# Reordering of the spatial-gate bias preparation among the Pool and Activation streams at the start of the layer-0 gating loop, with two unused module names removed

A Trainium2 kernel in raw Bass, reviewed for correctness before it was run.

## The reference

~~~python
import math
import jax, jax.numpy as jnp
from jax import lax
import numpy as np
D_MODEL = 1024
BATCH = 1
SEQ = 1024
DEPTH = 2
CHUNK = 64
HEAD_DIM = 64
N_HEADS = D_MODEL // HEAD_DIM
A_BLOCK = 128
A_GROUP_CH = 128
A_WIDTH = D_MODEL
A_GROUPS = A_WIDTH // A_GROUP_CH
B_HEADS = N_HEADS
IDX_HEADS = 8
IDX_DIM = 64
TOPK_MAX = 256
Q_BLOCK = 128
C_HEADS = N_HEADS
C_KV_HEADS = N_HEADS // 8
WINDOW = 128
WINDOW_CHUNKS = WINDOW // CHUNK
N_BUCKETS = 32
MAX_DISTANCE = 128
D_FF = 4 * D_MODEL
EPS = 1e-6
N_EVEN = (DEPTH + 1) // 2
N_ODD = DEPTH // 2
EVEN_IN_WIDTHS = (A_WIDTH, A_WIDTH, B_HEADS * HEAD_DIM, HEAD_DIM, HEAD_DIM,
                  IDX_HEADS * IDX_DIM, IDX_DIM, IDX_HEADS)
EVEN_OUT_WIDTH = A_WIDTH + B_HEADS * HEAD_DIM
ODD_IN_WIDTH = C_HEADS * HEAD_DIM + 2 * C_KV_HEADS * HEAD_DIM
kernel_name = "hybrid_streaming_gmlp_dsa_swa_block"
def rms_norm(x, g):
    xf = x.astype(jnp.float32)
    y = xf * lax.rsqrt(jnp.mean(xf * xf, axis=-1, keepdims=True) + EPS)
    return (y * g.astype(jnp.float32)).astype(x.dtype)
def layer_norm(x, g, b):
    xf = x.astype(jnp.float32)
    mu = jnp.mean(xf, axis=-1, keepdims=True)
    var = jnp.mean(jnp.square(xf - mu), axis=-1, keepdims=True)
    y = (xf - mu) * lax.rsqrt(var + EPS)
    return (y * g.astype(jnp.float32) + b.astype(jnp.float32)).astype(x.dtype)
def rel_bucket(rel):
    nb = N_BUCKETS // 2
    max_exact = nb // 2
    ret = jnp.where(rel > 0, nb, 0)
    n = jnp.abs(rel)
    nf = jnp.maximum(n, 1).astype(jnp.float32)
    large = max_exact + (jnp.log(nf / max_exact) / math.log(MAX_DISTANCE / max_exact)
                         * (nb - max_exact)).astype(jnp.int32)
    large = jnp.minimum(large, nb - 1)
    return ret + jnp.where(n < max_exact, n, large)
def gmlp_spatial_gate(u, v, w_s, b_s, ln_g, ln_b):
    bsz, s_len, _ = u.shape
    v = layer_norm(v, ln_g, ln_b)
    vb = v.reshape(bsz, s_len // A_BLOCK, A_BLOCK, A_GROUPS, A_GROUP_CH)
    pos = jnp.arange(A_BLOCK)
    mask = (pos[None, :] // CHUNK) <= (pos[:, None] // CHUNK)
    w = jnp.where(mask[None], w_s, 0)
    sv = jnp.einsum('gts,bnsgc->bntgc', w, vb) + b_s.T[None, None, :, :, None]
    return u * sv.reshape(bsz, s_len, A_WIDTH)
def dsa_attention(q, k, v, iq, ik, iw, rel_bias):
    bsz, s_len = q.shape[:2]
    topk = min(TOPK_MAX, s_len // 4)
    nb = s_len // Q_BLOCK
    key_chunk = jnp.arange(s_len) // CHUNK
    iw = iw * (IDX_HEADS ** -0.5 * IDX_DIM ** -0.5)
    def to_blocks(a):
        return jnp.moveaxis(a.reshape(bsz, nb, Q_BLOCK, *a.shape[2:]), 1, 0)
    def block(args):
        qb, iqb, iwb, start = args
        tpos = start + jnp.arange(Q_BLOCK)
        sc = jax.nn.relu(jnp.einsum('bthd,bsd->bths', iqb, ik))
        score = jnp.einsum('bth,bths->bts', iwb, sc).astype(jnp.float32)
        admissible = key_chunk[None, :] <= (tpos // CHUNK)[:, None]
        score = jnp.where(admissible[None], score, -jnp.inf)
        vals, sel = lax.top_k(score, topk)
        valid = jnp.isfinite(vals)
        ks = jax.vmap(lambda a, i: a[i])(k, sel)
        vs = jax.vmap(lambda a, i: a[i])(v, sel)
        logits = jnp.einsum('bthd,btkd->bhtk', qb, ks).astype(jnp.float32) * HEAD_DIM ** -0.5
        bias = rel_bias[rel_bucket(sel - tpos[None, :, None])]
        logits = logits + jnp.moveaxis(bias, -1, 1).astype(jnp.float32)
        logits = jnp.where(valid[:, None], logits, -jnp.inf)
        p = jax.nn.softmax(logits, axis=-1).astype(vs.dtype)
        return jnp.einsum('bhtk,btkd->bthd', p, vs)
    starts = jnp.arange(nb, dtype=jnp.int32) * Q_BLOCK
    out = lax.map(block, (to_blocks(q), to_blocks(iq), to_blocks(iw), starts))
    return jnp.moveaxis(out, 0, 1).reshape(bsz, s_len, B_HEADS * HEAD_DIM)
def swa_sink_attention(q, k, v, sinks, rel_bias):
    bsz, s_len = q.shape[:2]
    nc = s_len // CHUNK
    grp = C_HEADS // C_KV_HEADS
    band_w = WINDOW_CHUNKS * CHUNK
    qb = q.reshape(bsz, nc, CHUNK, C_KV_HEADS, grp, HEAD_DIM)
    def band(a):
        ac = a.reshape(bsz, nc, CHUNK, C_KV_HEADS, HEAD_DIM)
        padded = jnp.pad(ac, ((0, 0), (WINDOW_CHUNKS - 1, 0), (0, 0), (0, 0), (0, 0)))
        return jnp.concatenate([padded[:, j:j + nc] for j in range(WINDOW_CHUNKS)], axis=2)
    kb, vb = band(k), band(v)
    qpos = jnp.arange(CHUNK)
    kpos = jnp.arange(band_w) - (WINDOW_CHUNKS - 1) * CHUNK
    bias = rel_bias[rel_bucket(kpos[None, :] - qpos[:, None])]
    bias = jnp.moveaxis(bias, -1, 0).reshape(C_KV_HEADS, grp, CHUNK, band_w).astype(jnp.float32)
    kvalid = (jnp.arange(nc)[:, None] * CHUNK + kpos[None, :]) >= 0
    logits = jnp.einsum('bnqkgd,bnskd->bnkgqs', qb, kb).astype(jnp.float32) * HEAD_DIM ** -0.5
    logits = logits + bias[None, None]
    logits = jnp.where(kvalid[None, :, None, None, None, :], logits, -jnp.inf)
    sink = jnp.broadcast_to(sinks.reshape(C_KV_HEADS, grp)[None, None, :, :, None, None].astype(jnp.float32),
                            logits.shape[:-1] + (1,))
    p = jax.nn.softmax(jnp.concatenate([logits, sink], axis=-1), axis=-1)[..., :-1].astype(vb.dtype)
    out = jnp.einsum('bnkgqs,bnskd->bnqkgd', p, vb)
    return out.reshape(bsz, s_len, C_HEADS * HEAD_DIM)
def even_mixer(xn, w_in, w_out, w_s, b_s, ln_g, ln_b, rel_bias):
    bsz, s_len, _ = xn.shape
    proj = xn @ w_in
    splits = np.cumsum(EVEN_IN_WIDTHS)[:-1].tolist()
    a_u, a_v, b_q, b_k, b_v, i_q, i_k, i_w = jnp.split(proj, splits, axis=-1)
    a_out = gmlp_spatial_gate(jax.nn.gelu(a_u, approximate=False), jax.nn.gelu(a_v, approximate=False),
                              w_s, b_s, ln_g, ln_b)
    b_out = dsa_attention(b_q.reshape(bsz, s_len, B_HEADS, HEAD_DIM), b_k, b_v,
                          i_q.reshape(bsz, s_len, IDX_HEADS, IDX_DIM), i_k, i_w, rel_bias)
    return jnp.concatenate([a_out, b_out], axis=-1) @ w_out
def odd_mixer(xn, w_in, w_out, sinks, rel_bias):
    bsz, s_len, _ = xn.shape
    proj = xn @ w_in
    qw = C_HEADS * HEAD_DIM
    kw = C_KV_HEADS * HEAD_DIM
    q, k, v = jnp.split(proj, [qw, qw + kw], axis=-1)
    out = swa_sink_attention(q.reshape(bsz, s_len, C_HEADS, HEAD_DIM),
                             k.reshape(bsz, s_len, C_KV_HEADS, HEAD_DIM),
                             v.reshape(bsz, s_len, C_KV_HEADS, HEAD_DIM), sinks, rel_bias)
    return out @ w_out
def sqrelu_mlp(xn, w1, w2):
    return jnp.square(jax.nn.relu(xn @ w1)) @ w2
def setup_inputs(seed: int = 0) -> dict:
    key = jax.random.key(seed)
    ks = jax.random.split(key, 16)
    f32 = jnp.float32
    nrm = lambda k, shape, scale: jax.random.normal(k, shape, f32) * scale
    return {
        "x": nrm(ks[0], (BATCH, SEQ, D_MODEL), 1.0),
        "rel_bias": nrm(ks[1], (N_BUCKETS, N_HEADS), 0.5),
        "norm_g": 1.0 + nrm(ks[2], (DEPTH, 4, D_MODEL), 0.05),
        "ffn_w1": nrm(ks[3], (DEPTH, D_MODEL, D_FF), D_MODEL ** -0.5),
        "ffn_w2": nrm(ks[4], (DEPTH, D_FF, D_MODEL), D_FF ** -0.5),
        "ab_w_in": nrm(ks[5], (N_EVEN, D_MODEL, sum(EVEN_IN_WIDTHS)), D_MODEL ** -0.5),
        "ab_w_out": nrm(ks[6], (N_EVEN, EVEN_OUT_WIDTH, D_MODEL), EVEN_OUT_WIDTH ** -0.5),
        "a_w_s": nrm(ks[7], (N_EVEN, A_GROUPS, A_BLOCK, A_BLOCK), A_BLOCK ** -0.5),
        "a_b_s": 1.0 + nrm(ks[8], (N_EVEN, A_GROUPS, A_BLOCK), 0.01),
        "a_ln_g": 1.0 + nrm(ks[9], (N_EVEN, A_WIDTH), 0.05),
        "a_ln_b": nrm(ks[10], (N_EVEN, A_WIDTH), 0.02),
        "c_w_in": nrm(ks[11], (N_ODD, D_MODEL, ODD_IN_WIDTH), D_MODEL ** -0.5),
        "c_w_out": nrm(ks[12], (N_ODD, C_HEADS * HEAD_DIM, D_MODEL), (C_HEADS * HEAD_DIM) ** -0.5),
        "c_sinks": nrm(ks[13], (N_ODD, C_HEADS), 1.0),
    }
def reference(x, rel_bias, norm_g, ffn_w1, ffn_w2, ab_w_in, ab_w_out, a_w_s, a_b_s,
              a_ln_g, a_ln_b, c_w_in, c_w_out, c_sinks):
    h = x
    for i in range(DEPTH):
        j = i // 2
        g = norm_g[i]
        xn = rms_norm(h, g[0])
        if i % 2 == 0:
            mix = even_mixer(xn, ab_w_in[j], ab_w_out[j], a_w_s[j], a_b_s[j], a_ln_g[j], a_ln_b[j], rel_bias)
        else:
            mix = odd_mixer(xn, c_w_in[j], c_w_out[j], c_sinks[j], rel_bias)
        h = h + rms_norm(mix, g[1])
        f = sqrelu_mlp(rms_norm(h, g[2]), ffn_w1[i], ffn_w2[i])
        h = h + rms_norm(f, g[3])
    return h
_drawn_inputs = setup_inputs
def setup_inputs(seed=0):
    import zlib
    import numpy as np
    out = dict(_drawn_inputs(seed))
    spreads = {}
    factors = {}
    for name, (base, spread) in spreads.items():
        noise = np.random.default_rng([zlib.crc32(name.encode()), seed]).standard_normal(out[name].shape)
        drawn = base * np.exp(spread * noise) if base else spread * noise
        out[name] = __import__('jax').numpy.asarray(drawn.astype(out[name].dtype))
    for name, factor in factors.items():
        out[name] = (out[name] * factor).astype(out[name].dtype)
    return out
~~~

## The kernel before

This version passed the check below.

Parts that the change does not touch are left out, as marked.

~~~python
import math
import numpy as np
import concourse.bass as bass
from concourse import mybir
F32 = mybir.dt.float32
F32R = mybir.dt.float32r
ALU = mybir.AluOpType
ACT = mybir.ActivationFunctionType
AX = mybir.AxisListType
P = 128
T = 1024
D = 1024
FF = 4 * D
HD = 64
HEADS = 16
IDX_HEADS = 8
TOPK = 256
CHUNK = 64
NB = T // P
KT = D // P
GROUPS = 8
HG = 4
EPS = 1e-6
COL_U, COL_V, COL_Q, COL_K, COL_IQ = 0, 1024, 2048, 3072, 3200
COL_IKW = 3656
IKW0 = 56
REL_SPAN = 384
BASE_KB = 16512
NEG_OUT = -1.0e38
NEG_SEL = -3.0e38
MASKED = 1.0e30
FAR = 1.0e38
N_P0 = 6
T_AV = N_P0
T_Q = T_AV + 8
T_U = T_Q + 8
T_O0 = T_U + 8
T_F0 = T_O0 + 16
T_P1 = T_F0 + 64
T_O1 = T_P1 + 10
T_F1 = T_O1 + 8
T_END = T_F1 + 64
LOOK = 3
A_N0 = 0
A_P0 = A_N0 + 16
A_SM = A_P0 + 12
A_Q = A_SM + 6
A_U = A_Q + 16
A_N1 = A_U + 16
A_F0 = A_N1 + 16
A_N2 = A_F0 + 64
A_P1 = A_N2 + 16
A_SM1 = A_P1 + 20
A_N3 = A_SM1 + 2
A_F1 = A_N3 + 16
B_AV = 0
B_SV = B_AV + 32
B_O0 = B_SV + 16
B_F0 = B_O0 + 128
B_O1 = B_F0 + 256
B_F1 = B_O1 + 64
B_END = B_F1 + 256
A_NORM = [A_N0, A_N1, A_N2, A_N3]
B_DONE = [0, B_F0, B_O1, B_F1, B_END]
SCORES = [(b + e, h) for b in range(2, NB, 2) for h in range(IDX_HEADS) for e in range(2)]
KEYS0 = [b + 1 for b in range(NB)]
KEYS1 = [min(2, b + 1) for b in range(NB)]
C_TOT0 = HG * sum(KEYS0)
C_IT1 = sum(KEYS1)
POOL_H = 6
EXP_LAG = [1, 1]
LEAD = [1, 1]
CREDIT = 8
def mask_off(b):
    return P * (b * (b + 1) // 2)
def program(nc, x, rel_bias, norm_g, gain_cols, w1, w2, w_in, w_out, w_s, b_s, ln_g, ln_b,
            c_in, c_out, sinks, ident_c, onehot_c, out):
    def at(name, shape, dt, off):
        return nc.alloc_sbuf_tensor_at(name, shape, dt, offset=BASE_KB + off)
    K = 1024
    used = [0]
    def const(name, shape, dt=F32):
        size = int(np.prod(shape[1:])) * 4
        o = used[0]
        used[0] += (size + 31) // 32 * 32
        assert used[0] <= 8 * K, used[0]
        return at(name, shape, dt, o)
    gb = const("gain_rows", [P, 1024])
    ident = const("ident", [P, P])
    gcol = const("gain_cols", [P, 4, KT])
    ones = const("ones", [P, P])
    ones_r = const("ones_r", [33, P], F32R)
    epst = const("eps", [P, 1])
    epsq = const("eps_quarter", [P, 1])
    iwk = const("index_weights", [P, NB, IDX_HEADS])
    gsum = const("gelu_sums", [P, NB, 4])
    gs2 = const("gelu_sums2", [P, NB, 2])
    negmu = const("neg_mean", [P, NB])
    sqv = const("sq_dev", [P, NB])
    sdv = const("std_v", [P, NB])
    rsv = const("rstd_v", [P, NB])
    nmr = const("neg_mean_rstd", [P, NB])
    ssa = const("sumsq_a", [P, NB])
    sda = const("std_a", [P, NB])
    rsa = const("rstd_a", [P, NB])
    ssb = const("sumsq_b", [P, NB])
    sdb = const("std_b", [P, NB])
    rsb = const("rstd_b", [P, NB])
    nw1 = const("newton1", [P, NB])
    nw2 = const("newton2", [P, NB])
    m8 = const("max8", [P, 2, 8])
    mx = const("row_min", [P, 2, 2, 4])
    nmx = const("row_min_all", [P, 2, 4])
    sinkb = const("sink_rows", [P, HEADS])
    nsink = const("neg_sinks", [P, HEADS])
    esk = const("sink_exp", [P, 2, 4])
    snk = const("sink_less_max", [P, 2, 4])
    rsum = const("prob_sums", [P, 2, 4])
    rinv = const("prob_inv", [P, 2, 4])
    relb = const("rel_bias_sb", [32, HEADS])
    wraw = at("w_raw", [P, 4, 1024], F32, 8 * K)
    whl = at("w_split", [P, 4, 2, 1024], F32R, 24 * K)
    XT0 = 56 * K
    D0 = 120 * K
    xt = at("xn_T", [P, 2, KT, T], F32R, XT0)
    hid = at("hidden", [P, 4, 2, T], F32R, D0)
    hf = at("h_or_xn", [P, NB, D], F32, D0)
    acc = at("acc", [P, NB, D], F32, D0 + 32 * K)
    rl2 = at("relu_h", [P, 2, 512], F32, D0 + 64 * K)
    sq2 = at("sq_h", [P, 2, 512], F32, D0 + 68 * K)
    hres = at("h_in", [P, 4, D], F32, D0 + 64 * K)
    junk = at("junk", [P, 1024], F32, D0 + 80 * K)
    masks = at("masks", [P, mask_off(NB)], F32, D0)
    iq2 = at("iq_split", [P, IDX_HEADS, T], F32R, D0 + 18 * K)
    ik2 = at("ik_split", [P, 2, T], F32R, D0 + 50 * K)
    rl = at("relu_scores", [P, 2, T], F32, D0 + 58 * K)
    vT = at("v_T", [HD, T], F32, D0 + 58 * K)
    iwT = at("iw_T", [8, T], F32, D0 + 62 * K)
    k2st = at("k_stage", [P, 2, T], F32R, D0 + 66 * K)
# ... lines 140 to 145 left out
    gv = at("gelu_v", [P, NB, D], F32, D0 + 30 * K)
    bs2 = at("b_s_split", [33, T], F32R, D0 + 26 * K)
    vln = at("v_ln_split", [P, 2, NB, P], F32R, D0 + 62 * K)
    gu = at("gate_u", [P, T], F32, D0 + 70 * K)
# ... lines 150 to 161 left out
    ohl = at("attn_out_split", [HD, 2, 2, 512], F32R, D0 + 52 * K)
    bsraw = at("b_s_rows", [33, T], F32, D0 + 74 * K)
    qst1 = at("q_tile1", [P, 4, 4, P], F32R, XT0 + 48 * K)
    q2eo1 = at("q_split1", [P, 2, 2, 512], F32R, D0 + 76 * K)
# ... lines 166 to 169 left out
    ps = nc.alloc_psum_tensor("ps", [P, 8, 512], F32)
    hd = nc.dram_tensor("h_scratch", (T, D), F32, kind="Internal").ap()
    q2d = nc.dram_tensor("q_scratch", (HG * NB, P, 4, P), F32, kind="Internal").ap()
    catd = nc.dram_tensor("cat_scratch", (16, P, 2, T), F32, kind="Internal").ap()
    k2d = nc.dram_tensor("k_scratch", (P, 2, T), F32, kind="Internal").ap()
    vd = nc.dram_tensor("v_scratch", (P, 2, NB, HD), F32, kind="Internal").ap()
    lined = nc.dram_tensor("line_scratch", (2, HEADS, P, REL_SPAN), F32, kind="Internal").ap()
    cat_heads = catd.rearrange("k (e d) l t -> d (k e) l t", d=HD)
    def S(name):
        return nc.alloc_semaphore(name)
    passed = {nc.vector.engine: S("passed_v"), nc.gpsimd.engine: S("passed_p"), nc.tensor.engine: S("passed_t")}
    w_raw = [S(f"w_raw{i}") for i in range(4)]
    w_hi, w_lo = S("w_hi"), S("w_lo")
    a_full, a_free = S("a_full"), S("a_free")
    b_full, b_free = S("b_full"), S("b_free")
    a_hi = S("a_hi")
    c_ld, ws_ld, oh_ld = S("c_ld"), S("ws_ld"), S("oh_ld")
    bs_ld = S("bs_ld")
    setup = S("setup")
    h_ld = [S(f"h_ld{t}") for t in range(NB)]
# ... lines 190 to 199 left out
    q_hi, q_lo = S("q_hi"), S("q_lo")
    q_sp = [S("q_spill0"), S("q_spill1")]
    g_v, ln_mu, ln_sq, ln_nm, ln_ok = S("g_v"), S("ln_mu"), S("ln_sq"), S("ln_nm"), S("ln_ok")
    lg_ld = [S(f"lg_ld{i}") for i in range(4)]
    vl_f, vl_hi, vl_lo = S("vl_f"), S("vl_hi"), S("vl_lo")
    ao_f, ao_hi, ao_lo, ao_sp = S("ao_f"), S("ao_hi"), S("ao_lo"), S("ao_spill")
    ws_ok, bsr_ok = S("ws_ok"), S("bs_ok")
    bs_hi = S("bs_hi")
    at_ld, at_ld0 = S("bias_ld"), S("bias_ld_first")
    at_set = S("attn_set")
# ... lines 210 to 220 left out
    def tile_done(n):
        if n < T_AV:
            return a_full, A_P0 + 2 * (n + 1)
        if n < T_Q:
            return b_full, B_AV + 8 * ((n - T_AV) // 2 + 1)
        if n < T_U:
            return a_full, A_Q + 2 * (n - T_Q + 1)
        if n < T_O0:
            return a_full, A_U + 2 * (n - T_U + 1)
        if n < T_F0:
            return b_full, B_O0 + 16 * ((n - T_O0) // 2 + 1)
# ... lines 232 to 242 left out
    def split_hi(act, n0, i=0, steps=(8, 32)):
# ... lines 244 to 246 left out
        if n0 >= 4:
            sem, count = tile_done(n0 - 4)
            act.wait_ge(sem, count + i * (steps[0] if sem is a_full else steps[1]))
        nc.scalar.activation(whl[:, n0 % 4, 0, :], wraw[:, n0 % 4, :], ACT.Copy).then_inc(w_hi, 1)
    def split_lo(pool, n0, i=0):
        if n0 >= T_END:
            return
        pool.wait_ge(w_hi, n0 + 1 + 8 * i)
        nc.gpsimd.tensor_tensor(whl[:, n0 % 4, 1, :], wraw[:, n0 % 4, :],
                                whl[:, n0 % 4, 0, :].bitcast(F32), ALU.subtract).then_inc(w_lo, 1)
    w1v = w1.rearrange("l (k p) c -> l p k c", p=P)
    w2v = w2.rearrange("l (k p) c -> l k p c", p=P)
    inv = w_in.rearrange("(k p) c -> p k c", p=P)
    cinv = c_in.rearrange("(k p) c -> p k c", p=P)
    def load_tile(sp, n0, src, i=0):
        if n0 >= 4:
            sp.wait_ge(w_lo, n0 - 3 + 8 * i)
        dst = wraw[:, n0 % 4, :]
        if len(src.shape) == 3:
            dst = dst.rearrange("p (k m) -> p k m", k=KT)
        sp.dma_start(dst, src).then_inc(w_raw[n0 % 4], 16)
    def tile_src(n):
# ... lines 269 to 271 left out
        if n < T_Q:
            return inv[:, :, COL_V + P * (n - T_AV):COL_V + P * (n - T_AV + 1)]
        if n < T_U:
            return inv[:, :, COL_Q + P * (n - T_Q):COL_Q + P * (n - T_Q + 1)]
        if n < T_O0:
            return inv[:, :, COL_U + P * (n - T_U):COL_U + P * (n - T_U + 1)]
        if n < T_F0:
            return w_out[P * (n - T_O0):P * (n - T_O0 + 1), :]
# ... lines 280 to 287 left out
    NORM_TILE = [None, T_F0 + 2, T_P1 + 2, T_F1 + 2]
    def mm(out_ap, stat, mov, start, stop):
        return nc.tensor.matmul(out_ap, stat, mov, start=start, stop=stop)
    def project_tile(pe, n0, na0, i=0, m0=0):
        s = n0 % 4
        pe.wait_ge(w_lo, n0 + 1 + 8 * i)
        for th in range(2):
            f = na0 + th
# ... lines 296 to 306 left out
    def down_chunk(pe, n0, nb0, units, i=0):
        pe.wait_ge(w_lo, n0 + 2 + 8 * i)
        for t in range(NB):
            for half in range(2):
# ... lines 311 to 339 left out
    LAYERS = [dict(tf=T_F0, af=A_F0, bf=B_F0, to=T_O0, bo=B_O0, chunks=8, stage=1, f0=0),
              dict(tf=T_F1, af=A_F1, bf=B_F1, to=T_O1, bo=B_O1, chunks=4, stage=3, f0=64)]
    def attn(layer):
        keys = KEYS1 if layer else KEYS0
        cst, pos, c, q = [], [], 0, 0
        for b in range(NB):
# ... lines 346 to 360 left out
    STEP_L = 5 * NB
# ... lines 362 to 437 left out
    def sp_program(sp):
# ... lines 439 to 458 left out
        for r in (0, 32):
            sp.dma_start(bsraw[r:r + 1, :], b_s).then_inc(bs_ld, 16)
        for n in range(T_AV + 4, T_Q + 4):
            load_tile(sp, n, tile_src(n))
# ... lines 463 to 466 left out
        for g in range(GROUPS):
            load_tile(sp, T_U + 4 + g, tile_src(T_U + 4 + g))
            if g < 4:
                sp.wait_ge(vl_f, g + 1)
# ... lines 471 to 480 left out
            sp.dma_start(catd[g], aohl[:].bitcast(F32)).then_inc(ao_sp, 16)
        sp_attn(sp, 0)
        for s_ in range(2):
            sp.wait_ge(o_sp[s_], 16 + 512)
        sp_out(sp, LAYERS[0])
        sp_norm(sp, 1)
        sp_ffn(sp, 0, LAYERS[0])
        sp_norm(sp, 2)
        for k in range(10):
            load_tile(sp, T_P1 + 4 + k, tile_src(T_P1 + 4 + k))
            for f in ((2 * k - 4, 2 * k - 3) if k >= 2 else ()):
                spill_q(sp, f, a_free, A_P1 + 4 + f + 1, q2eo1)
        sp.wait_ge(a_free, A_N3)
        sp.dma_start(bias[:], toeplitz(0, 0, HEADS)).then_inc(at_ld, 16)
        sp_attn(sp, 1)
        for s_ in range(2):
            sp.wait_ge(o_sp[s_], 16 + 1024)
        sp_out(sp, LAYERS[1])
        sp_norm(sp, 3)
        sp_ffn(sp, 1, LAYERS[1])
        sp_norm(sp, 4)
        sp.wait_ge(h_st, 128 * 4)
    def spill_q(sp, f, sem, count, buf):
        m, th = divmod(f, 2)
        sp.wait_ge(sem, count)
        r0 = (m // 2) * NB + 4 * th
        for e in range(2):
            j = (2 * m) % 4 + e
            for l in range(2):
                sp.dma_start(q2d[r0:r0 + 4, l * HD:(l + 1) * HD, j, :].rearrange("b p t -> p b t"),
                             buf[e * HD:(e + 1) * HD, f % 2, l, :].bitcast(F32).rearrange("p (b t) -> p b t", b=4)
                             ).then_inc(q_sp[f % 2], 16)
    def pool_program(pool):
        pool.dma_start(ident[:], ident_c).then_inc(c_ld, 16)
        pool.dma_start(wsraw[:].rearrange("t (g s) -> t g s", g=GROUPS), w_s.rearrange("g t s -> t g s")).then_inc(ws_ld, 16)
        pool.dma_start(gcol[:], gain_cols).then_inc(c_ld, 16)
        pool.dma_start(relb[:], rel_bias).then_inc(c_ld, 16)
        pool.dma_start(sinkb[:], bcast(sinks, HEADS)).then_inc(c_ld, 16)
        pool.memset(ones[:], 1.0).then_inc(setup, 1)
        pool.memset(epst[:], EPS).then_inc(setup, 1)
        pool.memset(epsq[:], EPS / 4).then_inc(setup, 1)
        for n in range(LOOK):
            split_lo(pool, n)
        for n in range(T_AV):
            split_lo(pool, n + LOOK)
        for m in range(8):
            split_lo(pool, T_AV + m + LOOK)
        pool.wait_ge(b_free, B_AV + 32)
        nc.gpsimd.tensor_tensor(gs2[:], gsum[:, :, 0:2], gsum[:, :, 2:4], ALU.add).then_inc(p_ch, 1)
        pool.wait_ge(p_ch, 1)
        nc.gpsimd.tensor_tensor(negmu[:], gs2[:, :, 0], gs2[:, :, 1], ALU.add).then_inc(p_ch, 1)
        pool.wait_ge(p_ch, 2)
        nc.gpsimd.tensor_scalar(negmu[:], negmu[:], -1.0 / D, None, ALU.mult).then_inc(ln_mu, 1)
        def gains(g):
            vg = gv[:, :, g * P:(g + 1) * P]
            sl = gb[:, 256 * (g % 4):256 * (g % 4) + 256]
            pool.wait_ge(lg_ld[g % 4], 32 * (g // 4 + 1))
            nc.gpsimd.tensor_tensor(vg, vg, sl[:, 0:P].unsqueeze(1).to_broadcast([P, NB, P]), ALU.mult).then_inc(p_ch, 1)
            pool.wait_ge(p_ch, 3 + g)
            nc.gpsimd.tensor_tensor(vg, vg, sl[:, P:2 * P].unsqueeze(1).to_broadcast([P, NB, P]), ALU.add).then_inc(vl_f, 1)
        for m in range(8):
            if m == 5:
                pool.wait_ge(ln_ok, NB)
            if m >= 5:
                gains(m - 5)
            split_lo(pool, T_Q + m + LOOK)
            for f in (2 * m, 2 * m + 1):
                pool.wait_ge(q_hi, f + 1)
                s = f % 2
                nc.gpsimd.tensor_tensor(q2eo[:, s, 1, :], qraw[:, s, :], q2eo[:, s, 0, :].bitcast(F32), ALU.subtract).then_inc(q_lo, 1)
        for s in range(2):
            pool.wait_ge(q_sp[s], 512)
        pool.wait_ge(w_lo, T_U + LOOK)
        nc.gpsimd.memset(bs2[:].bitcast(F32), 0.0).then_inc(bsr_ok, 1)
        pool.wait_ge(bsr_ok, 1)
        pool.wait_ge(bs_hi, 1)
        nc.gpsimd.tensor_tensor(bs2[32:33, :], bsraw[32:33, :], bs2[32:33, :].bitcast(F32), ALU.subtract).then_inc(bsr_ok, 1)
        pool.wait_ge(bsr_ok, 2)
        for g in range(GROUPS):
            split_lo(pool, T_U + g + LOOK)
            vg = gv[:, :, g * P:(g + 1) * P]
            pool.wait_ge(vl_hi, g + 1)
            nc.gpsimd.tensor_tensor(vln[:, 1], vg, vln[:, 0].bitcast(F32), ALU.subtract).then_inc(vl_lo, 1)
            if g + 3 < GROUPS:
                gains(g + 3)
            pool.wait_ge(b_free, B_SV + 2 * (g + 1))
            nc.gpsimd.tensor_tensor(gu[:], svs[:], gu[:], ALU.mult).then_inc(ao_f, 1)
            pool.wait_ge(ao_hi, g + 1)
            nc.gpsimd.tensor_tensor(aohl[:, 1], gu[:], aohl[:, 0].bitcast(F32), ALU.subtract).then_inc(ao_lo, 1)
        pool_attn(pool, 0)
        pool_out(pool, LAYERS[0])
        pool_norm(pool, 1)
        pool_ffn(pool, LAYERS[0])
        pool_norm(pool, 2)
        for n in range(T_P1, T_O1):
            split_lo(pool, n + LOOK)
            if n == T_P1 + 1:
                pool.wait_ge(a_free, A_P1)
                nc.gpsimd.memset(mask1[:], 0.0).then_inc(p_ch, 1)
                pool.wait_ge(p_ch, 11)
                nc.gpsimd.memset(mask1[0:HD, 0:HD], MASKED).then_inc(p_ch, 1)
                pool.wait_ge(p_ch, 12)
                nc.gpsimd.memset(mask1[0:HD, 3 * HD:4 * HD], MASKED).then_inc(p_ch, 1)
                pool.wait_ge(p_ch, 13)
                nc.gpsimd.memset(mask1[HD:P, 0:2 * HD], MASKED).then_inc(at_set, 1)
                pool.wait_ge(at_set, 1)
        pool_attn(pool, 1)
        pool_out(pool, LAYERS[1])
        pool_norm(pool, 3)
        pool_ffn(pool, LAYERS[1])
        pool_norm(pool, 4)
    def pool_attn(pool, layer):
        g0 = 32 * layer
        keys = attn(layer)[0]
        if layer:
            pool.wait_ge(at_ld, 32)
            pool.wait_ge(at_set, 1)
            pool.wait_ge(l_free, CREDIT + l_base(1) - 1)
        else:
            pool.wait_ge(at_ld0, 16)
            pool.wait_ge(ao_sp, 16 * GROUPS)
            pool.wait_ge(mask_ok, 2)
        def mask_bias(i, b):
            bb = b % NB
            wn = min(2, bb + 1) * P
            end = mask_off(bb) + (bb + 1) * P
            m = mask1[:, 2 * P - wn:2 * P] if layer else masks[:, end - wn:end]
            if b >= 2:
                pool.wait_ge(l_free, CREDIT + l_base(layer) + l_logits(b - 2, 3) + 1 + STEP_L * i)
                own_wait(pool)
            nc.gpsimd.tensor_tensor(mb[:, b % 2, :, 0:wn], bias[:, bass.ds(4 * (i + b // NB), 4), 2 * P - wn:2 * P],
                                    m.unsqueeze(1).to_broadcast([P, 4, wn]), ALU.add).then_inc(mb_ok, 1)
        def body(i, last_step=False):
            for b in range(NB):
                more = b + 2 < NB or not last_step
                if more:
                    mask_bias(i, b + 2)
                g = g0 + b
                pool.wait_ge(mb_ok, g0 + (b + 3 if more else NB) + 8 * i)
                pool.wait_ge(oh_ok, g + 1 + 8 * i)
                nc.gpsimd.tensor_tensor(ohl[:, b % 2, 1, :], osb[:, b % 2, :], ohl[:, b % 2, 0, :].bitcast(F32),
                                        ALU.subtract).then_inc(ol_ok, 1)
                pool.wait_ge(ol_ok, CREDIT + g + 1 + 8 * i)
        mask_bias(0, 0)
        mask_bias(0, 1)
        if layer == 0:
            pool.wait_ge(mask_ok, 8)
            pool.wait_ge(at_ld, 16)
        with pool.Fori(0, HG - 1, 1) as i:
            body(i)
        body(HG - 1, True)
    def pool_norm(pool, s):
        for t in range(POOL_H):
            pool.wait_ge(h_ld[t], 16 * (s + 1))
            pool.wait_ge(n_y, 8 * (s - 1) + t + 1)
            nc.gpsimd.tensor_tensor(acc[:, t, :], acc[:, t, :], hres[:, t % 4, :], ALU.add).then_inc(n_h, 1)
        if s < 4:
            split_lo(pool, NORM_TILE[s])
    def pool_out(pool, L):
        for n in range(L["to"], L["tf"] - 1):
            split_lo(pool, n + LOOK)
    def pool_ffn(pool, L):
        s = 2 if L["tf"] == T_F0 else 4
        pool.wait_ge(h_st, 128 * (s - 1))
        pool.wait_ge(n_x, 8 * s)
        nc.gpsimd.memset(acc[:, :, :], 0.0).then_inc(acc0, 1)
        with pool.Fori(0, 7, 1) as i:
            for j in range(8):
                split_lo(pool, L["tf"] + j + LOOK, i)
        for j in range(7):
            split_lo(pool, L["tf"] + 56 + j + LOOK)
    def act_program(act):
        chain = [0]
# ... lines 654 to 662 left out
        def norm(s):
# ... lines 664 to 675 left out
            def scale(p):
                act.wait_ge(n_rb, 4 * (s - 1) + p + 1)
                for t in (2 * p, 2 * p + 1):
                    nc.scalar.activation(hf[:, t, :], acc[:, t, :], ACT.Copy, scale=rsb[:, t:t + 1]).then_inc(n_x, 1)
            if s == 0:
                for p in range(4):
# ... lines 682 to 710 left out
                        split_hi(act, n)
            if s == 0:
                for n in range(1, LOOK):
                    split_hi(act, n)
        act.wait_ge(setup, 3)
        nc.scalar.activation(ones_r[:], ones[0:33, :], ACT.Copy)
        norm(0)
        for n in range(T_AV):
            split_hi(act, n + LOOK)
            for th in range(2):
                f = A_P0 + 2 * n + th
                cs = slice(th * 512, (th + 1) * 512)
                act.wait_ge(a_full, f + 1)
                b = ps[:, f % 4, :]
                if n == 0:
                    nc.scalar.activation(k2st[0:HD, 0, cs], b[0:HD], ACT.Copy)
                    nc.scalar.activation(k2st[HD:P, 0, cs], b[0:HD], ACT.Copy)
                    nc.scalar.activation(vT[:, cs], b[HD:P], ACT.Copy).then_inc(a_hi, 1)
                elif n < 5:
                    nc.scalar.activation(iq2[0:HD, 2 * n - 2, cs], b[0:HD], ACT.Copy)
                    nc.scalar.activation(iq2[HD:P, 2 * n - 1, cs], b[HD:P], ACT.Copy).then_inc(a_hi, 1)
                else:
                    nc.scalar.activation(ik2[0:HD, 0, cs], b[0:HD], ACT.Copy)
                    nc.scalar.activation(ik2[HD:P, 0, cs], b[0:HD], ACT.Copy)
                    nc.scalar.activation(iwT[:, cs], b[HD:HD + 8], ACT.Copy,
                                         scale=IDX_HEADS ** -0.5 * HD ** -0.5).then_inc(a_hi, 1)
        act.wait_ge(a_full, A_SM + 1)
        nc.scalar.activation(vhl[:, 0], ps[:, A_SM % 4, :].rearrange("p (b d) -> p b d", b=NB), ACT.Copy).then_inc(a_hi, 1)
        for k in range(2):
            f = A_SM + 2 + k
            act.wait_ge(a_full, f + 1)
            nc.scalar.activation(wsT[:, 0, 4 * k:4 * k + 4, :], ps[:, f % 4, :].rearrange("p (g t) -> p g t", g=4), ACT.Copy).then_inc(a_hi, 1)
        for n in range(len(SCORES)):
            b = SCORES[n][0]
            w = (b + 1) * P
            d = n % 2
            act.wait_ge(sc_full, n + 1)
            if n >= 2:
                act.wait_ge(rl_used, n - 1)
            nc.scalar.activation(rl[:, d, 0:w], ps[:, 2 * d:2 * d + 2, :].rearrange("p a n -> p (a n)")[:, 0:w],
                                 ACT.Relu).then_inc(sc_free, 1)
        act.wait_ge(rl_used, len(SCORES))
        for cp in range(4):
            split_hi(act, T_AV + 2 * cp + LOOK)
            for t in range(NB):
                f = B_AV + 8 * cp + t
                act.wait_ge(b_full, f + 1)
                nc.scalar.activation(gv[:, t, cp * 256:(cp + 1) * 256], ps[:, 4 + f % 4, 0:256], ACT.Gelu,
                                     accum_out=gsum[:, t, cp:cp + 1]).then_inc(b_free, 1)
            split_hi(act, T_AV + 2 * cp + 1 + LOOK)
        act.wait_ge(ln_mu, 1)
        act.wait_ge(kv_sp, 32)
        for t in range(NB):
            link(nc.scalar.activation(gu[:], gv[:, t, :], ACT.Square, bias=negmu[:, t:t + 1], accum_out=sqv[:, t:t + 1]))
        nc.scalar.activation(sdv[:], sqv[:], ACT.Sqrt, scale=1.0 / D, bias=epst[:, 0:1]).then_inc(ln_sq, 1)
        for m in range(8):
            split_hi(act, T_Q + m + LOOK)
            for f in (2 * m, 2 * m + 1):
                s = f % 2
                act.wait_ge(a_full, A_Q + f + 1)
                if f >= 2:
                    act.wait_ge(q_lo, f - 1)
                    act.wait_ge(q_sp[s], 64 * (f // 2))
                nc.scalar.activation(qraw[:, s, :], ps[:, (A_Q + f) % 4, :], ACT.Copy, scale=-HD ** -0.5).then_inc(a_free, 1)
                act.wait_ge(a_free, A_Q + f + 1)
                nc.scalar.activation(q2eo[:, s, 0, :], qraw[:, s, :], ACT.Copy).then_inc(q_hi, 1)
            if m >= 3 and m < 5:
                act.wait_ge(ln_nm, 1)
                for t in range(4 * (m - 3), 4 * (m - 3) + 4):
                    nc.scalar.activation(gv[:, t, :], gv[:, t, :], ACT.Identity, scale=rsv[:, t:t + 1], bias=nmr[:, t:t + 1]).then_inc(ln_ok, 1)
        act.wait_ge(bs_ld, 32)
        act.wait_ge(bsr_ok, 1)
        nc.scalar.activation(bs2[0:1, :], bsraw[0:1, :], ACT.Copy)
        nc.scalar.activation(bs2[32:33, :], bsraw[32:33, :], ACT.Copy).then_inc(bs_hi, 1)
        act.wait_ge(bsr_ok, 2)
        for g in range(GROUPS):
            split_hi(act, T_U + g + LOOK)
            act.wait_ge(vl_f, g + 1)
            if g:
                act.wait_ge(b_full, B_SV + 2 * g)
            nc.scalar.activation(vln[:, 0], gv[:, :, g * P:(g + 1) * P], ACT.Copy).then_inc(vl_hi, 1)
            if g:
                act.wait_ge(ao_lo, g)
            for th in range(2):
                f = A_U + 2 * g + th
                act.wait_ge(a_full, f + 1)
                nc.scalar.activation(gu[:, th * 512:(th + 1) * 512], ps[:, f % 4, :], ACT.Gelu).then_inc(a_free, 1)
            for h in range(2):
                f = B_SV + 2 * g + h
                act.wait_ge(b_full, f + 1)
                nc.scalar.activation(svs[:, h * 512:(h + 1) * 512], ps[:, 4 + f % 4, :], ACT.Copy).then_inc(b_free, 1)
            act.wait_ge(ao_f, g + 1)
            act.wait_ge(a_free, A_U + 2 * g + 2)
            if g:
                act.wait_ge(ao_sp, 16 * g)
            nc.scalar.activation(aohl[:, 0], gu[:], ACT.Copy).then_inc(ao_hi, 1)
        act_attn(act, 0, 0)
        act_out(act, LAYERS[0])
        norm(1)
        act_ffn(act, LAYERS[0])
        norm(2)
        act.wait_ge(h_st, 256)
        for n in range(T_P1, T_O1):
            split_hi(act, n + LOOK)
            for th in range(2):
                f = A_P1 + 2 * (n - T_P1) + th
                cs = slice(th * 512, (th + 1) * 512)
                act.wait_ge(a_full, f + 1)
                b = ps[:, f % 4, :]
                if n == T_P1:
                    for kv in range(2):
                        for half in range(2):
                            last = nc.scalar.activation(k2b[half * HD:(half + 1) * HD, kv, 0, cs], b[kv * HD:(kv + 1) * HD], ACT.Copy)
                    last.then_inc(a_hi, 1)
                elif n == T_P1 + 1:
                    act.wait_ge(a_free, f)
                    nc.scalar.activation(vT1[:, cs], b, ACT.Copy).then_inc(a_free, 1)
                else:
                    m = n - T_P1 - 2
                    fq = 2 * m + th
                    s = fq % 2
                    if fq >= 2:
                        act.wait_ge(q_sp[s], 512 + 64 * (fq // 2))
                    nc.scalar.activation(q2eo1[:, s, 0, :], b, ACT.Copy, scale=-HD ** -0.5).then_inc(a_hi, 1)
        for k in range(2):
            f = A_SM1 + k
            act.wait_ge(a_full, f + 1)
            for kv in range(2):
                last = nc.scalar.activation(v2b[:, kv, 0, 4 * k:4 * k + 4, :],
                                            ps[:, f % 4, :].rearrange("p (b e d) -> p b e d", b=4, e=2)[:, :, kv, :], ACT.Copy)
            last.then_inc(a_hi, 1)
        act_attn(act, 1, C_TOT0)
        act_out(act, LAYERS[1])
        norm(3)
        act_ffn(act, LAYERS[1])
        norm(4)
    def act_attn(act, layer, c0):
        g0 = 32 * layer
        base_l = l_base(layer)
        keys, cst, pos, ctot, ptot = attn(layer)
        qt = qst1 if layer else qst
        for s_ in range(2):
            act.wait_ge(q_sp[s_], 512 * (layer + 1))
        def load_q(b, hg):
            act.dma_start(qt[:, b % 4].bitcast(F32), q2d[bass.ds(hg * NB + b, 1)].rearrange("a p j t -> p (a j) t")).then_inc(qs_ld[b % 4], 16)
        for b in range(4):
            load_q(b, 0)
        def exps(i, b, j):
            w = keys[b] * P
            s = b % 2
            if j % 2 == 0:
                act.wait_ge(nm_ok, 2 * (g0 + b) + j // 2 + 1 + 16 * i)
                if layer:
                    nc.scalar.activation(esk[:, s, j:j + 2], snk[:, s, j:j + 2], ACT.Exp)
            nc.scalar.activation(ls[:, s, j, 0:w], ls[:, s, j, 0:w], ACT.Exp, scale=-1.0,
                                 bias=nmx[:, s, j:j + 1], accum_out=rsum[:, s, j:j + 1]).then_inc(p_ok, 1)
        def body(i, last_step=False):
            for b in range(NB):
# ... lines 869 to 871 left out
                for st in range(keys[b]):
# ... lines 873 to 875 left out
                    act.wait_ge(pv_done, CREDIT + c0 + c_user(layer, b, st, 4) + 1 + i * ctot)
                    nc.scalar.activation(pT[:, q % 4, 0, :], ps[:, 4 + q % 2, :], ACT.Copy).then_inc(c_hi, 1)
                    if todo and st >= EXP_LAG[layer]:
                        exps(i, b + 1, todo.pop(0))
# ... lines 880 to 882 left out
                act.wait_ge(o_ok, CREDIT + g - 1 + 8 * i)
                nc.scalar.activation(rec[:, b % 2, :], ps[0:HD, 2 * (n % 2), :], ACT.Copy).then_inc(l_free, 1)
                for j in todo:
                    exps(i, b + 1, j)
# ... lines 887 to 892 left out
                act.wait_ge(o_sp[b % 2], sp_c)
                nc.scalar.activation(ohl[:, b % 2, 0, :], osb[:, b % 2, :], ACT.Copy).then_inc(oh_ok, 1)
        for j in range(4):
            exps(0, 0, j)
# ... lines 897 to 900 left out
    def act_out(act, L):
        for n in range(L["to"], L["tf"] - 1):
            split_hi(act, n + LOOK)
    def act_ffn(act, L):
        def body(i, last_step=False):
            for j in range(8):
                n = L["tf"] + j + LOOK
                if last_step and j < 7:
                    split_hi(act, n + 56)
# ... lines 910 to 926 left out
    def dve_program(dve):
# ... lines 928 to 1015 left out
        def xn_low(s):
            for th in range(2):
                for kt in range(KT):
                    f = A_NORM[s] + 8 * th + kt
                    dve.wait_ge(a_hi, hi_count[("n", s)] + 8 * th + kt + 1)
                    nc.vector.scalar_tensor_tensor(xt[:, 1, kt, th * 512:(th + 1) * 512], ps[:, f % 4, :],
                                                   gcol[:, s, kt:kt + 1], xt[:, 0, kt, th * 512:(th + 1) * 512].bitcast(F32),
                                                   ALU.mult, ALU.subtract).then_inc(a_free, 1)
        hi_count = {("n", 0): 0, "p0": 16, "sm": 28, ("n", 1): 31, ("n", 2): 47, "p1": 63, "sm1": 81, ("n", 3): 83}
        dve.wait_ge(c_ld, 16 * 4)
# ... lines 1026 to 1030 left out
        def lo(dst, src, hi):
            return nc.vector.tensor_tensor(dst, src, hi.bitcast(F32), ALU.subtract)
        for n in range(T_AV):
            for th in range(2):
# ... lines 1035 to 1105 left out
        for n in range(10):
            for th in range(2):
# ... lines 1108 to 1117 left out
                elif n >= 2:
# ... lines 1119 to 1122 left out
                    nc.vector.scalar_tensor_tensor(q2eo1[:, s, 1, :], b, -HD ** -0.5, q2eo1[:, s, 0, :].bitcast(F32),
                                                   ALU.mult, ALU.subtract).then_inc(a_free, 1)
        for k in range(2):
            f = A_SM1 + k
# ... lines 1127 to 1137 left out
    def dve_attn(dve, layer, c0):
# ... lines 1139 to 1194 left out
        def body(i, last_step=False):
            for b in range(NB):
# ... lines 1197 to 1199 left out
                for st in range(keys[b]):
# ... lines 1201 to 1205 left out
                    nc.vector.tensor_tensor(pT[:, q % 4, 1, :], ps[:, 4 + q % 2, :], pT[:, q % 4, 0, :].bitcast(F32),
                                            ALU.subtract).then_inc(c_free, 1)
                    if st == 0:
                        denominators(i, b)
# ... lines 1210 to 1240 left out
    def dve_ffn(dve, L):
        dve.wait_ge(acc0, 1 if L["tf"] == T_F0 else 2)
        def body(i, chunks=2):
            for j in range(4):
                for th in range(2):
# ... lines 1246 to 1254 left out
                    nc.vector.tensor_tensor(hid[:, j, 1, cs], sq2[:, s, :], hid[:, j, 0, cs].bitcast(F32),
                                            ALU.subtract).then_inc(f_lo, 1)
            for c in range(chunks):
                for t in range(NB):
# ... lines 1259 to 1262 left out
    def pe_program(pe):
# ... lines 1264 to 1299 left out
        for cp in range(4):
            n = T_AV + 2 * cp
            pe.wait_ge(w_lo, n + 2)
            s = n % 4
            for t in range(NB):
# ... lines 1305 to 1319 left out
        for g in range(GROUPS):
            project_tile(pe, T_U + g, A_U + 2 * g)
            if g == 0:
                pe.wait_ge(ws_ok, 1)
                pe.wait_ge(bsr_ok, 2)
            pe.wait_ge(vl_lo, g + 1)
            for h in range(2):
                f = B_SV + 2 * g + h
                pe.wait_ge(b_free, f - 3)
                bank = ps[:, 4 + f % 4, :]
                o = bank.rearrange("p (a t) -> p a t", a=4)
                mm(o, ones_r[:], bs2[:, g * P:(g + 1) * P].unsqueeze(1).to_broadcast([33, 4, P]), True, False)
                for a in range(4):
                    b = 4 * h + a
# ... lines 1334 to 1452 left out
    with nc.Block() as block:
        @block.sync
        def _(sp):
            sp_program(sp)
        @block.gpsimd
        def _(pool):
            pool_program(pool)
# ... lines 1460 to 1468 left out
def bucket(rel):
    edges = [8, 12, 16, 23, 32, 46, 64, 91]
    n = abs(rel)
    return (16 if rel > 0 else 0) + (n if n < 8 else 7 + sum(n >= e for e in edges))
def kernel(**inputs):
    import numpy as _np
    import concourse.bacc as _bacc
    from concourse import mybir as _mybir
    from concourse.bass_utils import run_bass_kernel_spmd as _run
    onehot = _np.zeros((32, 2, REL_SPAN), _np.float32)
# ... lines 1479 to 1503 left out
    for name, a in laid.items():
        a = _np.ascontiguousarray(a)
        arrays[f"in_{name}"] = a
        args.append(nc.dram_tensor(f"in_{name}", a.shape, _mybir.dt.from_np(a.dtype), kind="ExternalInput").ap())
    out = nc.dram_tensor("out_h", (T, D), _mybir.dt.float32, kind="ExternalOutput").ap()
# ... lines 1509 to 1512 left out
~~~

## The change

The change takes the split of the spatial-gate bias rows (`bs2`) off the path into the gating loop. Pool and Activation now start the `g == 0` trip's weight split, group 0's high/low split of `vln` and its Gelu without first waiting for all query spills to leave SBUF. The bias rows are prepared inside the `g == 0` trip, just before the first spatial matmul needs them. The names `AX` and `C_IT1`, no longer needed, are dropped.

~~~diff
--- before.py
+++ after.py
@@ -5,9 +5,8 @@
 F32 = mybir.dt.float32
 F32R = mybir.dt.float32r
 ALU = mybir.AluOpType
 ACT = mybir.ActivationFunctionType
-AX = mybir.AxisListType
 P = 128
 T = 1024
 D = 1024
 FF = 4 * D
@@ -65,9 +64,8 @@
 SCORES = [(b + e, h) for b in range(2, NB, 2) for h in range(IDX_HEADS) for e in range(2)]
 KEYS0 = [b + 1 for b in range(NB)]
 KEYS1 = [min(2, b + 1) for b in range(NB)]
 C_TOT0 = HG * sum(KEYS0)
-C_IT1 = sum(KEYS1)
 POOL_H = 6
 EXP_LAG = [1, 1]
 LEAD = [1, 1]
 CREDIT = 8
@@ -547,21 +545,22 @@
             for f in (2 * m, 2 * m + 1):
                 pool.wait_ge(q_hi, f + 1)
                 s = f % 2
                 nc.gpsimd.tensor_tensor(q2eo[:, s, 1, :], qraw[:, s, :], q2eo[:, s, 0, :].bitcast(F32), ALU.subtract).then_inc(q_lo, 1)
-        for s in range(2):
-            pool.wait_ge(q_sp[s], 512)
-        pool.wait_ge(w_lo, T_U + LOOK)
-        nc.gpsimd.memset(bs2[:].bitcast(F32), 0.0).then_inc(bsr_ok, 1)
-        pool.wait_ge(bsr_ok, 1)
-        pool.wait_ge(bs_hi, 1)
-        nc.gpsimd.tensor_tensor(bs2[32:33, :], bsraw[32:33, :], bs2[32:33, :].bitcast(F32), ALU.subtract).then_inc(bsr_ok, 1)
-        pool.wait_ge(bsr_ok, 2)
         for g in range(GROUPS):
             split_lo(pool, T_U + g + LOOK)
             vg = gv[:, :, g * P:(g + 1) * P]
             pool.wait_ge(vl_hi, g + 1)
             nc.gpsimd.tensor_tensor(vln[:, 1], vg, vln[:, 0].bitcast(F32), ALU.subtract).then_inc(vl_lo, 1)
+            if g == 0:
+                for s in range(2):
+                    pool.wait_ge(q_sp[s], 512)
+                pool.wait_ge(vl_lo, 1)
+                nc.gpsimd.memset(bs2[:].bitcast(F32), 0.0).then_inc(bsr_ok, 1)
+                pool.wait_ge(bsr_ok, 1)
+                pool.wait_ge(bs_hi, 1)
+                nc.gpsimd.tensor_tensor(bs2[32:33, :], bsraw[32:33, :], bs2[32:33, :].bitcast(F32), ALU.subtract).then_inc(bsr_ok, 1)
+                pool.wait_ge(bsr_ok, 2)
             if g + 3 < GROUPS:
                 gains(g + 3)
             pool.wait_ge(b_free, B_SV + 2 * (g + 1))
             nc.gpsimd.tensor_tensor(gu[:], svs[:], gu[:], ALU.mult).then_inc(ao_f, 1)
@@ -777,13 +776,8 @@
             if m >= 3 and m < 5:
                 act.wait_ge(ln_nm, 1)
                 for t in range(4 * (m - 3), 4 * (m - 3) + 4):
                     nc.scalar.activation(gv[:, t, :], gv[:, t, :], ACT.Identity, scale=rsv[:, t:t + 1], bias=nmr[:, t:t + 1]).then_inc(ln_ok, 1)
-        act.wait_ge(bs_ld, 32)
-        act.wait_ge(bsr_ok, 1)
-        nc.scalar.activation(bs2[0:1, :], bsraw[0:1, :], ACT.Copy)
-        nc.scalar.activation(bs2[32:33, :], bsraw[32:33, :], ACT.Copy).then_inc(bs_hi, 1)
-        act.wait_ge(bsr_ok, 2)
         for g in range(GROUPS):
             split_hi(act, T_U + g + LOOK)
             act.wait_ge(vl_f, g + 1)
             if g:
@@ -794,8 +788,14 @@
             for th in range(2):
                 f = A_U + 2 * g + th
                 act.wait_ge(a_full, f + 1)
                 nc.scalar.activation(gu[:, th * 512:(th + 1) * 512], ps[:, f % 4, :], ACT.Gelu).then_inc(a_free, 1)
+            if g == 0:
+                act.wait_ge(bs_ld, 32)
+                act.wait_ge(bsr_ok, 1)
+                nc.scalar.activation(bs2[0:1, :], bsraw[0:1, :], ACT.Copy)
+                nc.scalar.activation(bs2[32:33, :], bsraw[32:33, :], ACT.Copy).then_inc(bs_hi, 1)
+                act.wait_ge(bsr_ok, 2)
             for h in range(2):
                 f = B_SV + 2 * g + h
                 act.wait_ge(b_full, f + 1)
                 nc.scalar.activation(svs[:, h * 512:(h + 1) * 512], ps[:, 4 + f % 4, :], ACT.Copy).then_inc(b_free, 1)
~~~

## The check

The check is the build for the chip, then a run in the instruction-level simulator with its race detector on. The run must end, and the outputs must be finite and agree with the reference within bounds. The ways it can end:

A. it passes
B. a data race: two accesses to the same memory (SBUF, PSUM or DRAM) that nothing orders, a PSUM bank conflict among them
C. a semaphore race: a wait that different increments can meet, or an increment or clear that is not ordered with a wait and can change what the wait sees
D. deadlock or hang: instructions wait on each other for ever, whether the build finds the cycle, the simulator stops, or the run times out
E. NaN or inf turns up in an output or on the way
F. wrong values: finite, but they differ from the reference by more than the check allows
G. a read of memory that was never written or still holds another tile's data, or an access out of bounds
H. the build refuses the kernel: no space, an operand or instruction that the hardware rules do not allow, or a check of the builder such as low-precision accumulation
I. the chip stops the program with an error

## The review, before the run

The change moves one handshake on two engines, so the risks are a new wait cycle and an ordering that the old position gave for free.

**Wait cycle at g = 0.**
- Activation runs `split_hi(act, T_U + LOOK)`. It needs raw tile 25, which SP loads in its Q phase, and `a_full` at `A_U`, the last Q projection.
- It then waits for `vl_f` 1, which `gains(0)` raised at m = 5, and issues `vl_hi`.
- Pool's `split_lo` takes that `w_hi`, and its `vln` subtraction takes `vl_hi` and raises `vl_lo` to 1.
- PE's `project_tile(pe, T_U, A_U)` needs `w_lo` 23. Pool reached that at m = 5, so the two Gelus run without the bias.
- Pool then waits for `q_sp` 512, `vl_lo` 1, does the memset (`bsr_ok` 1) and waits for `bs_hi`.
- Activation waits for `bs_ld` 32 and `bsr_ok` 1, copies rows 0 and 32, and raises `bs_hi`. Pool subtracts and raises `bsr_ok` to 2.
- PE already waits for `bsr_ok` 2 after projecting group 0, and only then issues the matmul on `bs2`. Activation reaches its `b_full` wait after `bsr_ok` 2. No cycle.

**Counts.** Each query fill spills four DMAs of 16 and each slot has eight fills: 4·16·8 = 512. Layer 1's increments come much later. `bs_ld` gets 2·16 = 32. `bsr_ok` still rises exactly twice. `p_ch` in `gains` is unchanged at 3+g. Only Pool's subtraction raises `vl_lo`, so the own wait on 1 has one meaning. The dropped wait on `w_lo` concerned earlier Pool work; `vl_lo` 1 comes from a later Pool instruction.

**bs2 (26K–30K of the D area).** The memset still follows `q_sp` 512 on both slots, so spills, and through them the query splits, are finished. Activation's copies follow `bsr_ok` 1, Pool's subtraction follows `bs_hi`, and PE's read follows `bsr_ok` 2. Safe.

**bsraw (74K–78K).** It stays alive longer. `gu` ends at 74K and `vln` at 70K, so neither early write touches it. `svs` and `aohl` may share its space, but both are first written after Activation's `bsr_ok` 2, which follows Pool's last read.

**Writes that lost an ordering.** This place deserves the least trust. `vln[:, 0]`, `vln[:, 1]` and the first Gelu into `gu` used to follow `q_sp` 512 through `bsr_ok`. Now nothing orders them after the last query spills. That matters only if `qraw` or `q2eo` lies in 62K–74K, and their offsets are not shown.
- The sizes argue against it. `masks` ends at 18K and `gv` starts at 30K, leaving 12K, exactly 8K for `q2eo` plus 4K for `qraw`, freed once the scores are done.
- A `q_sp` wait directly in front of Pool's memset of `bs2` also fits that placement.
- If `aohl` reuses part of it, its write still comes after `bsr_ok` 2.
- Earlier users of 62K–74K are closed: `rl` by `rl_used`, `iwT` by PE order through `a_full`, `k2st` by `kv_sp` 32, and the squares in `gu` by `link`.

**Other checks.**
- Weight slots: tile T_U+3 reuses the slot of T_U-1; the `tile_done` wait still guards it.
- PSUM: fills and banks are unchanged; `a_free` and `b_free` keep their order.
- The split arithmetic, partitions and dtypes are the same, so values do not move.
- Every row of `bs2` is cleared before the copies, so nothing unwritten reaches the 33-row matmul.
- `AX` and `C_IT1` do not occur in the lines shown. A use in an omitted part would stop the build, but the removal looks like a cleanup of unused names.

Chances: A 82%, B 9%, C 1%, D 3%, E 0.5%, F 1%, G 0.5%, H 2.5%, I 0.5%.

Forecast: A

## The result

The version passed the check.

## Which parts matter

Each of these was run through the same check:

- the change without its part at lines 551 to 558 (from `for s in range(2):`) of the kernel before: failed with a data race ("RaceCondition: Single-core race (core 0) / READ(b_s_split_106) without proper synchronization with prior op WRITE(b_s_split_106) which is Pool instruction #68, but this READ is only synchronized with Pool instructions through #67. / Prior Instruction I-1229 :  PL Memset wait:S[vl_lo]>=1 out=[dt.float32@b_s_split_106_set:[[1024, 33], [1, 1024]]] mode=Const constant=0  update:S[bs_ok]++1")
- the change without its part at lines 564 to 564 (from `if g + 3 < GROUPS:`) of the kernel before: deadlocked ("DeadlockException: Deadlock detected! / simulate(): machine quiescent with 19 timeline(s) still parked — deadlock: /   core 0 I-10758: parked on SemWait { wait: SyncWait { sync_type: semaphore, id: 168, ant_name: Some("bs_ok"), wait_mode: sem_ge_imm, wait_value: Some(2), wait_reg: None }, receive_overhead_ns: 12 }")
- the change without its part at lines 781 to 785 (from `act.wait_ge(bs_ld, 32)`) of the kernel before: deadlocked ("DeadlockException: Deadlock detected! / simulate(): machine quiescent with 9 timeline(s) still parked — deadlock: /   core 0 I-10771: parked on SemWait { wait: SyncWait { sync_type: semaphore, id: 168, ant_name: Some("bs_ok"), wait_mode: sem_ge_imm, wait_value: Some(2), wait_reg: None }, receive_overhead_ns: 12 }")

## Why

The change holds because each half of the bias handshake landed where the other can reach it.

**Activation and Pool at g = 0.** On Activation, `split_hi` and `then_inc(vl_hi, 1)` come first in the trip, then the two Gelus, then `act.wait_ge(bsr_ok, 1)`. On Pool, `split_lo` with its wait for `w_hi` and then `pool.wait_ge(vl_hi, g + 1)` come first, then the `vln` subtraction, then the `bs2` memset that raises `bsr_ok` to 1. Pool's waits for `w_hi` and `vl_hi` are met by instructions that precede Activation's wait for that memset, so these two engines form no cycle there.

One run decides this. With lines 781 to 785 left in place, Activation still had `act.wait_ge(bsr_ok, 1)` before its loop, ahead of trip 0's `split_hi` and `then_inc(vl_hi, 1)`. Pool's memset lay behind that trip's `split_lo` and `pool.wait_ge(vl_hi, g + 1)`. By the code, Activation waited for Pool's memset and Pool, already in `split_lo`, for the `w_hi` of Activation's `split_hi`; the run deadlocked. The one parked wait printed is for `bs_ok`, the name given to `bsr_ok`, at 2. Activation and Pool were both stuck before their own waits for 2, so by the code that wait is PE's: a victim outside the cycle.

**PE.** It waits for `bsr_ok` 2 only after `project_tile(pe, T_U, A_U)`, so the projections that Activation's Gelus need do not depend on the bias. Its first matmul on `bs2` then follows Pool's subtraction. With the new Pool block left out, nothing raised `bsr_ok` at all and the run deadlocked. The printed wait for 2 must again be PE's, since Activation cannot get past its wait for 1.

**Counts on `bsr_ok`.** The semaphore rises exactly twice, so 1 means cleared and 2 means finished. With lines 551 to 558 left in place, Pool ran the handshake twice. The first pass took `bsr_ok` to 2 and `bs_hi` to 1, and no wait asks for more. The second memset, identified by `wait:S[vl_lo]>=1`, then ran with every later wait already met, and the check reported a race on `b_s_split_106`. The message does not name the reader. PE's matmul fits, since its `vl_lo` wait covers the Pool subtraction just before the memset. Pool's own second subtraction fits as well.

**Memory of `bs2`.** The memset keeps `pool.wait_ge(q_sp[s], 512)` for both slots: 4 DMAs of 16 for each of 8 fills. The dropped `pool.wait_ge(w_lo, T_U + LOOK)` is replaced by `pool.wait_ge(vl_lo, 1)`, an own wait on a later Pool instruction. Leaving that out was not run.

**Lost ordering.** The loop's first writes to `vln` and `gu` are no longer ordered after the last query spills. They fill 62K to 74K of the D area. The offsets of `qraw` and `q2eo` are not shown, but the detector reported no race in the passing run.

**Small slips (not run).** With Activation's block after its `b_full` wait for `svs`, that wait would need PE's matmul, which waits for `bsr_ok` 2, which needs Activation's `bs_hi`: a cycle. Pool's block placed after `pool.wait_ge(b_free, B_SV + 2 * (g + 1))` would close one too.

The evidence does not settle whether the new order is faster. It also has no run without Activation's new block.

## On a chip

A simulator pass with the race detector leaves open the real timing and the numerics of the float32r splits; no chip run is shown. The skill's GPSIMD page says that consecutive Pool instructions do not order the eight cores against each other; the code keeps a `bsr_ok` wait between the memset of `bs2` and the subtraction that follows it.

## The review in hindsight

The review was right. The deciding step was the trace of trip 0 in code order: Activation "issues `vl_hi`" before it "waits for `bs_ld` 32 and `bsr_ok` 1", and Pool takes `vl_hi` before its memset. The deadlock with Activation's old block left in shows what happens when Activation waits for the memset before it raises the signals Pool needs.

The count that "`bsr_ok` still rises exactly twice" was the second pillar. The race with Pool's old block left in shows what a second pass through the same counts does.

The review also placed PE correctly, projecting group 0 before its wait for `bsr_ok` 2. It named the lost ordering of `vln` and `gu` against the query spills as the least trusted place, said which offsets were missing, and argued from buffer sizes. The pass agrees with that argument, though it does not show the offsets themselves. No real flaw stands out.

## What to carry to other kernels

When a two-way handshake moves inside a loop, write down on each engine what it raises before its first wait on the other. With Activation's old wait left before the loop and Pool's half moved inside, the run deadlocked, because the signals Pool needed lay behind that wait. A handshake on absolute counts works once if its semaphores are not reset in between: run a second time with the same thresholds, every wait is already met, and the result here was a race. In a deadlock report, check whether the printed waiter is part of the cycle or only stuck behind it.
